# A change to a kernel

A Trainium2 kernel in raw Bass. Each change is traced through the code before it is run; then its result is given, and at the end why.

## The inputs

From the reference program:

~~~python
D_MODEL = 1024
BATCH = 1
SEQ = 256
DEPTH = 1
MIX_WIDTH = D_MODEL
SGU_GROUPS = 4
SGU_CH = D_MODEL // 8
SGU_WIDTH = SGU_GROUPS * SGU_CH
CHUNK = 128
DIFF_HEADS = 4
DIFF_QK_DIM = D_MODEL // 16
DIFF_V_DIM = 2 * DIFF_QK_DIM
DIFF_QK_WIDTH = DIFF_HEADS * 2 * DIFF_QK_DIM
DIFF_WIDTH = DIFF_HEADS * DIFF_V_DIM
Q_BLOCK = 128
IN_WIDTH = 2 * SGU_WIDTH + 2 * DIFF_QK_WIDTH + DIFF_WIDTH
MEM_LEN = 256
MEM_HEADS = 4
MEM_HEAD_DIM = D_MODEL // MEM_HEADS
MEM_WIDTH = MEM_HEADS * MEM_HEAD_DIM
N_GROUPS = 4
EXPERTS_PER_GROUP = 8
N_EXPERTS = N_GROUPS * EXPERTS_PER_GROUP
TOP_K = 2
D_EXPERT = D_MODEL // 2
EXPERT_BLOCK = 128
RMS_EPS = 1e-6
LN_EPS = 1e-5
N_MIXERS = 2
ATT_HEADS = 8
ATT_HEAD_DIM = D_MODEL // ATT_HEADS
MOBA_BLOCK = 256
MOBA_TOPK = 3
MOBA_QUERY_CHUNK = 32
MLSTM_HEADS = 8
MLSTM_DV = D_MODEL // MLSTM_HEADS
MLSTM_DQK = MLSTM_DV // 2
MLSTM_CHUNK = 64
GATE_SOFTCAP = 15.0
D_FF = 4 * D_MODEL
N_ATTN_LAYERS = (DEPTH + N_MIXERS - 1) // N_MIXERS
def setup_inputs(seed=0):
    out = dict(first_inputs(seed))
    for name, value in second_inputs(seed + 1).items():
        if name != "x":
            out[name + "_2"] = value
    return out
def setup_inputs(seed=0):
    import zlib
    import numpy as np
    out = dict(_drawn_inputs(seed))
    spreads = {}
    factors = {'sgu_ln_b': 3.914,
     'lambda_k1': 4.558,
     'lambda_q2': 4.616,
     'norm_xq': 2.844,
     'norm_mem': 3.618,
     'b_router_group': 50.016,
     'b_router_expert': 30.916,
     'norm_ffn': 3.055}
    for name, (base, spread) in spreads.items():
        noise = np.random.default_rng([zlib.crc32(name.encode()), seed]).standard_normal(out[name].shape)
        drawn = base * np.exp(spread * noise) if base else spread * noise
        out[name] = __import__('jax').numpy.asarray(drawn.astype(out[name].dtype))
    for name, factor in factors.items():
        out[name] = (out[name] * factor).astype(out[name].dtype)
    return out
~~~

## The kernel

This version passes the check below. Parts that the changes do not touch are left out, as marked.

~~~python
import math
import concourse.bass as bass
from concourse import mybir
F32 = mybir.dt.float32
I32 = mybir.dt.int32
F32R = mybir.dt.float32r
BF16 = mybir.dt.bfloat16
ALU = mybir.AluOpType
ACT = mybir.ActivationFunctionType
AX = mybir.AxisListType.X
P = 128
PIECE = 4096
# ... lines 13 to 15 left out
TILE = 8192
FOUR = 4
# ... lines 18 to 21 left out
class Count:
    def __init__(self, nc, name, order):
        self.sem = nc.alloc_semaphore(name)
        self.value = {}
        self.made = 0
        for key in order:
            self.value[key] = len(self.value) + 1
    def at(self, key):
        return self.sem, self.value[key]
    def inc(self, key):
        self.made += 1
        assert self.value[key] == self.made, key
        return self.sem, 1
class Chain:
    def __init__(self, nc, name):
        self.sem = nc.alloc_semaphore(name)
        self.made = 0
    def inc(self):
        self.made += 1
        return self.sem, 1
    def last(self):
        return self.sem, self.made
class Banks:
    def __init__(self, nc, plan, prefix):
        turn, kept, self.bank = list(range(8)), {}, {}
        uses = [[] for _ in range(8)]
        for word in plan.split():
# ... lines 49 to 62 left out
    def freed(self, name):
        return self.free[self.bank[name]].at(name)
    def inc(self, name):
        return self.free[self.bank[name]].sem, 1
# ... lines 67 to 69 left out
class Loads:
    def __init__(self, nc):
        self.nc, self.sems = nc, {}
    def inc(self, name):
        if name not in self.sems:
            self.sems[name] = self.nc.alloc_semaphore("load_" + name)
        return self.sems[name], 16
    def after(self, name, n):
        return self.inc(name)[0], 16 * n
class Handoffs:
    AHEAD = 3
    def __init__(self, nc, prefix):
        names = ("onehot", "route", "piece", "xT_even", "xT_odd", "turned", "routeT", "gate_up_first", "gate_up", "silu", "hidden",
                 "hidden_turned", "hiddenT", "down", "slot_weight", "y_high", "y", "scattered")
        self.sems = {name: nc.alloc_semaphore(prefix + name) for name in names}
        for name in names:
            nc.gpsimd.sem_inc(self.sems[name], self.AHEAD)
    def at(self, name, experts):
        return self.sems[name], experts + self.AHEAD
    def inc(self, name):
        return self.sems[name], 1
# ... lines 91 to 104 left out
mt2@4 mt3@5 mo2@6 mo3@7 fT00@4 fT01@5 logT0@6 fT10@4 fT11@5 logits@6 logT1@7
# ... lines 106 to 109 left out
pT00@4 pT01@5 pT10@6 pT11@7 +v0.0 +v0.1 -v0.0 -v0.1 q0 r1 k0 q1 s0 s1 k1 q2 t0 t1 s2 s3 k2 a0 a1
q3 t2 t3 s4 s5 k3 a2 a3 +v1.0@4 +v1.1@5 t4 t5 s6 s7 +o.0.0@0 +o.0.1@1 +o.1.0@2 +o.1.1@3 -v1.0 -v1.1
a4@6 a5@7 t6@4 t7@5 a6@6 a7@7 -o.0.0 -o.0.1 -o.1.0 -o.1.1
fT00@4 fT01@5 fT10@6 fT11@7 f0 f1 r2 f2 f3 f4 f5 f6 f7 f8 f9 f10 f11 f12 f13 f14@0 f15@7
+y.0.0@0 +y.0.1@1 +y.1.0@2 +y.1.1@3
"""
def build_program(nc, a, out):
    _, S, D = a["x"].shape
    NH = S // P
    KC = D // P
# ... lines 120 to 126 left out
    NE = a["b_router_expert"].shape[1]
    EPG = NE // NG
    DE = a["w_down"].shape[2] * P // D
# ... lines 130 to 133 left out
    assert (S, D, M, CHUNK, DE, KC, NH) == (256, 1024, 256, 128, 512, 8, 2)
    HALF = KC // 2
# ... lines 136 to 139 left out
    PE, DVE, SC, POOL, SP = nc.tensor, nc.vector, nc.scalar, nc.gpsimd, nc.sync
    at = -(-nc.sbuf_base // 32) * 32
# ... lines 142 to 157 left out
    gains = nc.alloc_sbuf_tensor("gains", [P, 6, KC], F32)
    small = nc.alloc_sbuf_tensor("small", [P, 128], F32)
    pos = nc.alloc_sbuf_tensor("pos", [P, NH, NE + PAD], F32)
# ... lines 161 to 179 left out
    lanes2, parts2 = pieces(3, 4, 5, 6), weight_parts("w2", slot_at(0), slot_at(0) + 2 * TILE)
    parts2.append([rounded(f"w2_{part}2", UNIT, slot_at(7) + k * TILE) for k, part in enumerate(("high", "low"))])
    def columns(w, i):
        return w.rearrange("(c p) n -> p c n", p=P)[:, :, 256 * i:256 * (i + 1)]
    def half_rows(w, j, i):
        return w.rearrange("(c p) n -> p c n", p=P)[:, HALF * i:HALF * (i + 1), 512 * j:512 * (j + 1)]
# ... lines 186 to 201 left out
    second = {
        "v0.0": half_rows(w_qkv, 4, 0), "v0.1": half_rows(w_qkv, 4, 1), "q0": columns(w_qkv, 0),
# ... lines 204 to 208 left out
    for i in range(NF):
        second[f"f{i}"] = columns(w_up2, i)
    for i in range(NF):
        second[f"y{i}"] = row_pair(w_down2, i)
    order1, order2 = list(first), list(second)
    w_first, w_second = a["w_gate_up_first"], a["w_gate_up_second"]
    def buffers(order, alone, three_from=None):
        of, before, held, turn, turns = {}, {}, {}, 0, (0, 1)
# ... lines 217 to 223 left out
    buffer1, buffer2 = buffers(order1, {"om3": "qm3"}, "km0"), buffers(order2, {"o3": None})
    w_down = a["w_down"]
    loads = Loads(nc)
    lane1_sem = [nc.alloc_semaphore(f"first_lane{i}") for i in range(len(lanes1))]
    lane2_sem = [nc.alloc_semaphore(f"second_lane{i}") for i in range(len(lanes2))]
    slot_sem = [nc.alloc_semaphore(f"expert_slot{i}") for i in range(RING)]
    high1 = Count(nc, "first_high", order1)
    split1 = Count(nc, "first_split", order1)
# ... lines 232 to 240 stand in the diff
    bank1 = Banks(nc, FIRST_BANKS, "first_")
    consts = Count(nc, "constants", ("zero", "ones", "half", "ident", "dist", "alibi", "iota", "tri1", "tri", "rank"))
# ... lines 243 to 249 left out
    turned = Count(nc, "turned", [f"hT{h}{c}" for h in range(2) for c in range(2)] + ["rh"]
                   + [f"memT{h}{c}" for h in range(2) for c in range(2)]
                   + ["sguw", "oT0", "oT1"]
                   + [f"{t}{h}{c}" for t in ("xqT", "fT", "pT") for h in range(2) for c in range(2)] + ["r1"]
                   + [f"eT{h}{c}" for h in range(2) for c in range(2)] + ["r2"])
    norm_wide = Count(nc, "norm_wide", ("h0", "h1", "r10", "r11", "r20", "r21"))
    z_gained = Count(nc, "final_gained", ("columns", 0, 1))
# ... lines 257 to 264 stand in the diff
    exped = Count(nc, "exped", [u for u in heads if u[0] != "m"])
    softened = Count(nc, "softened", heads)
# ... lines 267 to 289 left out
    G_MIX, G_XQ, G_MEM, G_FFN, G_PRE2, G_FFN2 = range(6)
# ... lines 291 to 339 left out
    wr = R[:, 0:KC * NR].rearrange("p (c n) -> p c n", c=KC)
# ... lines 341 to 358 left out
    def open_bank(plan, name):
        if before := plan.before(name):
            PE.wait_ge(*before)
        return banks[plan.bank[name]]
# ... lines 363 to 365 left out
    def three(o, lhs, rhs, start, stop):
        (lh, ll), (rh, rl) = lhs, rhs
# ... lines 368 to 374 stand in the diff
        order = [(n, k) for n in range(2) for k in range(KC)]
        if ready:
            order.sort(key=lambda nk: nk[1] // HALF)
        for n, k in order[pairs]:
# ... lines 379 to 384 stand in the diff
            last.then_inc(*unit.inc(u))
    def rows(u, plan, split, unit, early, parts, buffer, x, into, first_row, n_rows, closing, ready=None,
             halves=(0, 1), row_ready=None, closed=None):
        if not row_ready:
            PE.wait_ge(*split.at(u))
        w = [t[:, :].rearrange("p (c n) -> p c n", c=n_rows) for t in parts[buffer[0][u]]]
        for h in halves:
            if ready:
                PE.wait_ge(*ready[h])
            for j, name in enumerate(into[h]):
                for c in range(n_rows):
                    f = first_row + c
                    if row_ready and h == halves[0]:
                        PE.wait_ge(*row_ready[c])
                    last = three(banks[plan.bank[name]][:, :], [t[:, f, h * P:(h + 1) * P] for t in x],
                                 [t[:, c, 512 * j:512 * (j + 1)] for t in w], f == 0, closing and c == n_rows - 1)
                if closed and closing and j == 0:
                    last.then_inc(*closed.inc(name))
            last.then_inc(*(early.inc(u) if h == 0 else unit.inc(u)))
    def turn(plan, tag, ready, count_tag=None, src=XN, halves=(0, 1)):
        s = src.rearrange("t h (c p) -> t h c p", p=P)
        for h in halves:
            for r in ready[h]:
                PE.wait_ge(*r)
            for c4 in range(2):
                bank = open_bank(plan, f"{tag}{h}{c4}")
                for c in range(4):
                    last = PE.transpose(bank[:, c * P:(c + 1) * P], s[:, h, 4 * c4 + c, :], ident[:, :])
                last.then_inc(*turned.inc(f"{count_tag or tag}{h}{c4}"))
    def round_high(u, order, lanes, lane_sem, parts, buffer, high, unit):
        n = order.index(u)
        SC.wait_ge(lane_sem[n % len(lanes)], 16 * (n // len(lanes) + 1))
        if buffer[1][u]:
            SC.wait_ge(*unit.at(buffer[1][u]))
        SC.activation(parts[buffer[0][u]][0][:, :], lanes[n % len(lanes)], ACT.Copy).then_inc(*high.inc(u))
    def evacuate(plan, name, dst, scale=1.0, func=None):
# ... lines 421 to 427 stand in the diff
            for c in range(4):
                k = 4 * c4 + c
# ... lines 430 to 435 stand in the diff
    def scale_half(tag, h, dst, src):
        SC.wait_ge(*rstd.at(f"{tag}{h}"))
        SC.activation(dst[:, h, 512:1024], src[:, h, 512:1024], ACT.Copy, scale=stat(tag, h)).then_inc(*rows_s.inc(f"{tag}{h}"))
    def take_low(u, order, lanes, parts, buffer, high, split):
        n = order.index(u)
# ... lines 441 to 456 stand in the diff
        DVE.wait_ge(*squares.at(name))
        DVE.tensor_scalar(r, r, RMS_EPS, None, ALU.add).then_inc(*meansq.inc(name))
        DVE.wait_ge(*rstd.at(name))
        DVE.tensor_scalar(dst[:, h, 0:512], src[:, h, 0:512], r, None, ALU.mult).then_inc(*rows_v.inc(name))
# ... lines 461 to 470 left out
    def load_row(name, src):
        SP.dma_start(bc[:, :], src.partition_broadcast(P).rearrange("q l n -> q (l n)")).then_inc(*loads.inc(name))
    def first_sync():
# ... lines 474 to 481 left out
        for half, name in enumerate(("sgu_ln_g", "sgu_ln_b")):
            SP.dma_start(bc[:, 512 * half:512 * (half + 1)],
# ... lines 484 to 490 left out
        for i in (G_MEM, G_XQ, G_FFN, G_PRE2, G_FFN2):
# ... lines 492 to 499 left out
        for n in range(2):
            w = (6 + 3 * n) % RING
            for i, src in enumerate((w_first, w_second, w_down)):
                if src is not w_down:
                    SP.wait_ge(*split1.at(last_in[w + i]))
                elif n == 0:
# ... lines 506 to 508 left out
                SP.dma_start(ring[:, (w + i) * PIECE:(w + i + 1) * PIECE], src[n]).then_inc(slot_sem[w + i], 16)
        SP.wait_ge(*unit1.at("om3"))
    def first_gpsimd():
        POOL.memset(ident[:, :], 0.0).then_inc(*consts.inc("zero"))
        POOL.memset(ones[:, :], 1.0).then_inc(*consts.inc("ones"))
        POOL.memset(minus_half, -0.5).then_inc(*consts.inc("half"))
# ... lines 515 to 552 left out
    def first_tensor():
        def f(u, x, ready=(), pairs=slice(0, 2 * KC)):
            features(u, bank1, split1, unit1, parts1, buffer1, x, ready, pairs)
        def r(u, x, into, first_row, n_rows, closing, ready=None, halves=(0, 1)):
            rows(u, bank1, split1, unit1, early1, parts1, buffer1, x, into, first_row, n_rows, closing, ready, halves)
        def out_rows(tag, x, unit, ready=None, halves=(0, 1)):
            into = [[f"{tag}.{h}.{j}" for j in range(2)] for h in range(NH)]
            if unit == 0:
# ... lines 561 to 563 left out
            r(f"{tag}{unit}", x, into, 2 * unit, 2, unit == 3, ready, halves)
# ... lines 565 to 567 left out
        def diff_scores(u):
# ... lines 569 to 573 left out
            for i, name in enumerate((f"s{u}a", f"s{u}b")):
                rows_ = slice(i * DQK, (i + 1) * DQK)
# ... lines 576 to 621 left out
        def logits_turned(h):
            PE.wait_ge(*bank1.freed(f"fT{h}0"))
            PE.wait_ge(*bank1.freed(f"fT{h}1"))
            bank = open_bank(bank1, f"logT{h}")
            for k in range(KC):
                last = PE.matmul(bank[0:NR, 0:P], wr[:, k, :], XT[:, k, h * P:(h + 1) * P], start=k == 0,
                                 stop=k == KC - 1)
# ... lines 629 to 642 left out
        def mem_apply(h):
            pT = scratch(h).rearrange("p (k q) -> p k q", q=S)
# ... lines 645 to 649 left out
            for c in range(2):
                for kb in range(M // P):
                    o = h * MHD + c * P
                    last = PE.matmul(bank[:, c * S:(c + 1) * S], vm[:, kb, o:o + P], pT[:, kb, :],
# ... lines 654 to 656 left out
        turn(bank1, "hT", [(loads.after(f"x{h}", 1),) for h in range(NH)], src=X)
        open_pair("v")
        for half in range(2):
            u = f"v.{half}"
            rows(u, bank1, split1, unit1, early1, parts1, buffer1, hT, [["v.0"], ["v.1"]], 4 * half, 4, half == 1,
                 [bank1.freed(f"hT{h}{half}") for h in range(NH)],
                 row_ready=[row_split.at(f"{u}{c}") for c in range(3)] + [split1.at(u)])
        f("u0", hT)
        bank = open_bank(bank1, "rh")
# ... lines 666 to 670 left out
        turn(bank1, "memT", [(rows_v.at(f"mem{h}"), rows_s.at(f"mem{h}")) for h in range(NH)], src=memX)
        f("q0", hT)
        PE.wait_ge(*loads.after("sgu", 4))
        bank = open_bank(bank1, "sguw")
# ... lines 675 to 679 left out
        r("val.0", hT, [["val.0"], ["val.1"]], 0, 4, False, halves=(0,))
        diff_scores(0)
        r("val.0", hT, [["val.0"], ["val.1"]], 0, 4, False, halves=(1,))
# ... lines 683 to 695 left out
        f("km0", memT, pairs=slice(0, KC))
# ... lines 697 to 699 left out
        f("km0", memT, pairs=slice(KC, 2 * KC))
# ... lines 701 to 716 left out
        f("km3", memT, pairs=slice(0, 11))
        o_turn(0)
        f("km3", memT, pairs=slice(11, 2 * KC))
        PE.wait_ge(*bank1.freed("oT0"))
        out_rows("out", mixedT, 2, halves=(0,))
# ... lines 722 to 727 left out
        for half in range(2):
# ... lines 729 to 776 left out
        bank = open_bank(bank1, "ranks")
# ... lines 778 to 784 left out
    def first_scalar():
        def high(u):
            round_high(u, order1, lanes1, lane1_sem, parts1, buffer1, high1, unit1)
# ... lines 788 to 797 left out
        def feature_out(u, dst, scale=1.0, func=None):
# ... lines 799 to 959 left out
        SC.dma_start(wr, a["w_router"].rearrange("p (c n) -> p c n", c=KC)).then_inc(*loads.inc("router"))
# ... lines 961 to 964 left out
        def token_chunks(h):
            SC.wait_ge(*turned.at(f"fT{h}1"))
# ... lines 967 to 970 left out
            last.then_inc(*bank1.inc(f"fT{h}1"))
# ... lines 972 to 992 left out
    def first_vector():
# ... lines 994 to 1078 left out
        def token_chunks(h):
            DVE.wait_ge(*turned.at(f"fT{h}0"))
            DVE.tensor_tensor(XT[:, 0:4, h * P:(h + 1) * P],
                              banks[bank1.bank[f"fT{h}0"]][:, :].rearrange("p (c t) -> p c t", c=4),
                              gains[:, G_FFN, 0:4].unsqueeze(2).to_broadcast([P, 4, P]),
                              ALU.mult).then_inc(*bank1.inc(f"fT{h}0"))
# ... lines 1085 to 1144 left out
        turned_lows(bank1, "memT", 0, memT, G_MEM)
# ... lines 1146 to 1162 left out
        for n in range(NH):
            DVE.wait_ge(*sgu_high.at(n))
            o = slice(n * P, (n + 1) * P)
# ... lines 1166 to 1191 left out
        for qb in range(NH):
# ... lines 1193 to 1196 left out
            o = slice(qb * P, (qb + 1) * P)
# ... lines 1198 to 1209 left out
        turned_lows(bank1, "xqT", 0, xqT, G_XQ)
        turned_lows(bank1, "xqT", 1, xqT, G_XQ)
# ... lines 1212 to 1243 left out
    def over_groups(dst, sel, h):
        return DVE.tensor_tensor(dst.rearrange("p (g e) -> p g e", g=NG),
                                 sel[:, h, :].unsqueeze(1).to_broadcast([P, NG, EPG]),
                                 hot_g[:, h, :].unsqueeze(2).to_broadcast([P, NG, EPG]), ALU.mult)
    def choose_experts():
        def wide(ap, n):
            return ap.to_broadcast([P, NH, n])
        def first_max_a(hot, top_, src, n):
            DVE.wait_ge(*own_v.last())
            DVE.tensor_reduce(top_, src, AX, ALU.max).then_inc(*own_v.inc())
        def first_max_b(hot, top_, src, n):
            DVE.tensor_tensor(hot, src, wide(top_, n), ALU.is_equal).then_inc(*own_v.inc())
# ... lines 1256 to 1297 left out
        DVE.scalar_tensor_tensor(out=el2, in0=hot1, scalar=-3.0e38, in1=el, op0=ALU.mult, op1=ALU.add).then_inc(*own_v.inc())
# ... lines 1299 to 1312 left out
    def find_places():
        DVE.wait_ge(*logits_mm.at("ranks"))
        place = pos[:, :, 0:NE]
        ranks = banks[bank1.bank["ranks"]]
        DVE.scalar_tensor_tensor(out=place, in0=ranks[:, 0:2 * NE].rearrange("p (h n) -> p h n", h=NH), scalar=1.0,
# ... lines 1318 to 1349 left out
    XTE = [arena[i][:, 0:KC * FOUR * SLOTS].rearrange("p (c s) -> p c s", c=KC) for i in (2, 0)]
# ... lines 1351 to 1363 left out
    NPIECES = KC // 2
    K4 = DE // P
    def gather(q, four, p, bank, width=FOUR * SLOTS):
# ... lines 1367 to 1375 left out
        last.then_inc(*q.inc("piece"))
# ... lines 1377 to 1388 left out
    def gate_up(q, n, place, buffer, e, half, chunks_=range(KC // 2)):
        xs = XTE[buffer][:, :, e * SLOTS:(e + 1) * SLOTS]
        wgu = piece(place).rearrange("p (c m n) -> p m c n", c=KC // 2, m=2)
        for c in chunks_:
            k = half * KC // 2 + c
            for t in range(JT):
                last = PE.matmul(GU[t * SLOTS:(t + 1) * SLOTS, 0:NGU], xs[:, k, :],
                                 wgu[:, :, c, t * (DE // JT):(t + 1) * (DE // JT)], start=k == 0, stop=k == KC - 1,
                                 tile_position=(0, t * SLOTS), skip_group_check=True)
        if KC // 2 - 1 in chunks_:
            last.then_inc(*q.inc("gate_up" if half else "gate_up_first"))
        return last
    def turn_hidden(q, n):
        PE.wait_ge(*q.at("hidden", n + 1))
        PE.wait_ge(*q.at("hiddenT", n))
# ... lines 1404 to 1414 stand in the diff
                                 wd[:, k, (t ^ odd) * NY:((t ^ odd) + 1) * NY], start=k == 0, stop=k == K4 - 1,
                                 tile_position=(0, t * SLOTS), skip_group_check=True)
            if half_read and k == K4 // 2 - 1:
                last.then_inc(half_read, 1)
        last.then_inc(*q.inc("down"))
# ... lines 1420 to 1432 left out
    def xT_even_out(q, four, p, buffer, gate_up_read, width=FOUR * SLOTS):
        SC.wait_ge(*q.at("piece", NPIECES * four + p + 1))
        SC.wait_ge(*q.at("gate_up", gate_up_read))
        for c in range(2):
            k = 2 * p + c
            last = SC.activation(XTE[buffer][:, k, 0:width], GATH[:, c * width:(c + 1) * width], ACT.Copy,
                                 scale=gain_ffn[:, k:k + 1])
        last.then_inc(*q.inc("xT_even"))
    def silu_out(q, n):
        SC.wait_ge(*q.at("gate_up", n + 1))
        SC.wait_ge(*q.at("hidden", n))
        SC.activation(SILU, GU[:, 0:DE // JT], ACT.Silu).then_inc(*q.inc("silu"))
    def hiddenT_out(q, n):
        SC.wait_ge(*q.at("hidden_turned", n + 1))
        SC.wait_ge(*q.at("down", n))
        SC.activation(HT[:, 0:HCH * P], MISC[:, 256:256 + HCH * P], ACT.Copy).then_inc(*q.inc("hiddenT"))
    def y_high_out(q, n, b, odd, turned_, scattered, halves_done=None):
        SC.wait_ge(*q.at("down", n + 1))
        SC.wait_ge(*q.at("scattered", scattered))
        SC.wait_ge(*q.at("slot_weight", turned_))
        for i in range(JT):
            p, t = slice(i * SLOTS, (i + 1) * SLOTS), i ^ odd
            last = SC.activation(Y[t][0][p, :], DN[p, 0:NY], ACT.Copy, scale=SLOT_WEIGHT[p, b, t:t + 1])
            if halves_done and i == 0:
                last.then_inc(halves_done, 1)
        last.then_inc(*q.inc("y_high"))
    def build_onehots(q, e, width, places, pieces_read):
        DVE.wait_ge(*q.at("piece", pieces_read))
# ... lines 1461 to 1483 left out
    def xT_odd_out(q, four, p, buffer, bank, gate_up_read, width=FOUR * SLOTS):
        DVE.wait_ge(*q.at("piece", NPIECES * four + p + 1))
        DVE.wait_ge(*q.at("gate_up", gate_up_read))
        wide = [P, 2, width]
        DVE.tensor_tensor(XTE[buffer][:, 2 * p:2 * p + 2, 0:width],
# ... lines 1489 to 1501 left out
    def y_low_out(q, n, b, odd, halves_done=None, first_low=None):
        for i in range(JT):
# ... lines 1504 to 1507 left out
            p, t = slice(i * SLOTS, (i + 1) * SLOTS), i ^ odd
# ... lines 1509 to 1513 left out
    def load_piece(place, src, sem):
        SP.dma_start(piece(place), src).then_inc(sem, 16)
    def expert_of(src, e):
        return src[bass.ds(e, 1), :, :].rearrange("o p n -> (o p) n")
# ... lines 1518 to 1525 left out
    def landed(n):
        own = places_of(n)
        return [16 * sum(LOADS_OF.get(m, (1, 1, 1))[part] for m in range(n + 1) for part, p in enumerate(places_of(m))
                         if p == place) for place in own]
    def piece(place):
        return extra[:, :] if place == EXTRA else ring[:, place * PIECE:(place + 1) * PIECE]
# ... lines 1532 to 1536 left out
    def tensor_step(n):
        s, four, buffer, pair, odd = n % FOUR, n // FOUR, n // FOUR % 2, n // 2, n % 2
        b = pair % 3
        first, second, dn = places_of(n)
        value_first, value_second, value_dn = landed(n)
# ... lines 1542 to 1544 left out
        PE.wait_ge(place_sem[first], value_first)
# ... lines 1546 to 1548 left out
        PE.wait_ge(*q.at("routeT", n + 1))
        if n == 1:
            gate_up(q, n, first, buffer, s, 0, (0, 1)).then_inc(quarters, 1)
# ... lines 1552 to 1559 stand in the diff
            gate_up(q, n, second, buffer, s, 1)
        for p in pieces_at(n):
            if p % 2:
                gather_odd(q, four + 1, p)
        if not odd:
            scatter(q, n, n, (b + 2) % 3, 0, False)
        turn_hidden(q, n)
        if not odd:
# ... lines 1568 to 1575 stand in the diff
            if p % 2 == 0:
                xT_even_out(q, four + 1, p, (four + 1) % 2, FOUR * four)
        silu_out(q, n)
        hiddenT_out(q, n)
        y_high_out(q, n, pair % 3, n % 2, pair * 2 + 2, pair)
    def vector_step(n):
        s, four, pair, odd = n % FOUR, n // FOUR, n // 2, n % 2
        b = pair % 3
        if odd:
# ... lines 1585 to 1590 left out
        routeT_out(q, n + 1, (b + odd) % 3, 1 - odd, pair + odd - 2, GU)
        if s == FOUR - 1 and four + 2 < NE // FOUR:
            build_onehots(q, FOUR * (four + 2), FOUR, iota, NPIECES * (four + 2))
# ... lines 1594 to 1604 stand in the diff
            load_piece(first, w_first[n], place_sem[first])
            load_piece(second, w_second[n], place_sem[second])
            load_piece(dn, w_down[n], place_sem[dn])
        elif n == 3:
            SP.wait_ge(*vgain.at(1))
            load_piece(dn, w_down[n], place_sem[dn])
            SP.wait_ge(quarters, 1)
            load_half(first, w_first[n], 0)
            SP.wait_ge(*q.at("gate_up_first", 1))
            load_half(first, w_first[n], 1)
            SP.wait_ge(quarters, 2)
            load_half(second, w_second[n], 0)
# ... lines 1617 to 1623 stand in the diff
            SP.wait_ge(quarters, 3)
            load_half(second, w_second[n], 0)
            SP.wait_ge(*q.at("gate_up_first", 2))
            load_half(second, w_second[n], 1)
            SP.wait_ge(quarters, 4)
            load_half(dn, w_down[n], 0)
            SP.wait_ge(*q.at("gate_up", 2))
            load_half(dn, w_down[n], 1)
        else:
# ... lines 1633 to 1641 stand in the diff
            PE.wait_ge(*rows_low.at(h))
        first, second, dn = places_of(0)
        gather(q, 0, 0, GATH)
        gather(q, 0, 1, DN)
        PE.wait_ge(place_sem[first], 16)
        PE.wait_ge(*bank1.freed("ranks"))
        PE.wait_ge(*q.at("xT_even", 1))
        gate_up(q, 0, first, 0, 0, 0, (0, 1)).then_inc(quarters, 1)
        gather(q, 0, 2, GATH)
        PE.wait_ge(*q.at("xT_odd", 1))
        gate_up(q, 0, first, 0, 0, 0, (2, 3))
        gather(q, 0, 3, DN)
        PE.wait_ge(*q.at("xT_even", 2))
        PE.wait_ge(place_sem[second], 16)
        gate_up(q, 0, second, 0, 0, 1, (0, 1)).then_inc(quarters, 1)
        turn_route(q, 0, 0, 0, 1, MISC)
        PE.wait_ge(*q.at("xT_odd", 2))
        gate_up(q, 0, second, 0, 0, 1, (2, 3))
        gather_even(q, 1, 0)
        PE.wait_ge(*q.at("routeT", 1))
# ... lines 1662 to 1668 stand in the diff
        silu_out(q, 0)
        hiddenT_out(q, 0)
        xT_even_out(q, 1, 0, 1, 0)
        y_high_out(q, 0, 0, 0, 2, 0)
# ... lines 1673 to 1693 left out
    LAST = NE // 2 - 1
    last_rows_high, last_rows_low = nc.alloc_semaphore("last_rows_high"), nc.alloc_semaphore("last_rows_low")
# ... lines 1696 to 1704 stand in the diff
    take_low("v0.0", order2, lanes2, parts2, buffer2, high2, split2)
    def load_second(u):
        n = order2.index(u)
        if n >= len(lanes2):
            SP.wait_ge(*split2.at(order2[n - len(lanes2)]))
        c = second[u].shape[1]
        SP.dma_start(lanes2[n % len(lanes2)].rearrange("p (c n) -> p c n", c=c),
                     second[u]).then_inc(lane2_sem[n % len(lanes2)], 16)
    SP.wait_ge(*q.at("down", NE - 3))
    for u in order2[0:2]:
        load_second(u)
    SP.wait_ge(*q.at("gate_up_first", NE - 2))
    for u in order2[2:4]:
        load_second(u)
    SP.wait_ge(*q.at("gate_up", NE - 1))
    load_row("norm_final", a["norm_final"].rearrange("(l n) -> l n", l=1))
    SP.wait_ge(*q.at("down", NE - 2))
    for u in order2[4:6]:
        load_second(u)
    for u in order2[6:8]:
        load_second(u)
    engines = (PE, DVE, SC, POOL, SP)
    for engine in engines:
# ... lines 1728 to 1730 left out
    spill_sem = [nc.alloc_semaphore(f"spill_weights{i}") for i in range(3)]
    spill_iota_sem = nc.alloc_semaphore("spill_iota")
    SPILL_GATE, SPILL_DOWN = 7, 2
    passes = S // SLOTS - 1
    def spill_sync(e, n):
        SP.wait_ge(*sq.at("down", n))
        for place, src, sem in ((SPILL_GATE, w_first, spill_sem[0]), (SPILL_GATE + 1, w_second, spill_sem[1]),
                                (SPILL_DOWN, w_down, spill_sem[2])):
            load_piece(place, expert_of(src, e), sem)
    def spill_tensor(n):
# ... lines 1741 to 1751 left out
        gate_up(sq, n, SPILL_GATE, 0, 0, 0)
        gate_up(sq, n, SPILL_GATE + 1, 0, 0, 1)
# ... lines 1754 to 1757 left out
        down(sq, n, piece(SPILL_DOWN), 0)
        scatter(sq, n + 1, 2 * n + 2, 0, 0, False)
        scatter(sq, n + 1, 2 * n + 2, 0, 1, True)
    def spill_scalar(n):
# ... lines 1762 to 1765 left out
        y_high_out(sq, n, 0, 0, 2 * n + 2, n)
# ... lines 1767 to 1775 left out
    last_pair_scattered = nc.alloc_semaphore("last_pair_scattered")
    rows_cleared = nc.alloc_semaphore("rows_cleared")
    with nc.If(spill > 0):
        scatter(q, NE, NE, LAST % 3, 0, False)
        scatter(q, NE, NE, LAST % 3, 1, False, last_pair_scattered)
        for engine in engines:
# ... lines 1782 to 1796 left out
        for engine in engines:
# ... lines 1798 to 1802 left out
    tokens0_scattered = nc.alloc_semaphore("tokens0_scattered")
    scatter(q, NE, NE, LAST % 3, 0, False, tokens0_scattered, (last_rows_low, 1))
    scatter(q, NE, NE, LAST % 3, 1, True)
    bank2 = Banks(nc, SECOND_BANKS, "second_")
    xT2 = [chunks(rounded("xT_high", 2048, arena_at + 2 * TILE)), chunks(rounded("xT_low", 2048, slot_at(2)))]
# ... lines 1808 to 1817 left out
    stored = nc.alloc_semaphore("stored")
    def second_sync():
        load_second(order2[8])
        SP.wait_ge(*z_gained.at(1))
        load_row("mix_post", a["norm_mix_post_2"])
        for u in order2[9:25]:
# ... lines 1824 to 1826 left out
        for u in order2[25:]:
            load_second(u)
        for h in range(NH):
            for j in range(2):
                o = slice(512 * j, 512 * (j + 1))
# ... lines 1832 to 1834 left out
    def second_gpsimd():
# ... lines 1836 to 1841 left out
        rsqrt("pre0", stat("pre", 0))
        rsqrt("pre1", stat("pre", 1))
# ... lines 1844 to 1854 stand in the diff
                for h in halves:
                    for j in range(2):
                        open_bank(bank2, f"{tag}.{h}.{j}")
            r(f"{tag}{unit}", x, into, 2 * unit, 2, unit == of - 1, halves=halves, closed=closed2)
# ... lines 1859 to 1875 left out
        def own_apply(h):
            pT = scratch(h)
# ... lines 1878 to 1882 left out
            hd = slice(h * DH2, (h + 1) * DH2)
            PE.matmul(bank[:, 0:S], v2[:, 0, hd], pT[:, 0:S], start=True, stop=False)
            PE.matmul(bank[:, P:S], v2[:, 1, hd], pT[:, S:S + P], start=False, stop=True).then_inc(*applied.inc(f"a{h}"))
# ... lines 1886 to 1888 left out
        def turn_sum(tag, h, src, ready, count_tag):
            for c4 in range(2):
                PE.wait_ge(*ready[c4])
                bank = open_bank(bank2, f"{tag}{h}{c4}")
                for c in range(4):
                    o = (4 * c4 + c) * P
                    last = PE.transpose(bank[:, c * P:(c + 1) * P], src[:, h, o:o + P], ident[:, :])
                last.then_inc(*turned.inc(f"{count_tag}{h}{c4}"))
# ... lines 1897 to 1900 left out
                last = PE.transpose(bank[:, h * P:(h + 1) * P], wide[r][:, h * P:(h + 1) * P], ident[:, :])
            last.then_inc(*turned.inc(r))
# ... lines 1903 to 1911 stand in the diff
        f("q1", xT2)
        own_scores(0)
        own_scores(1)
        f("k1", xT2)
        f("q2", xT2)
# ... lines 1917 to 1920 left out
        f("k2", xT2)
        own_apply(0)
        own_apply(1)
        f("q3", xT2)
# ... lines 1925 to 1928 left out
        f("k3", xT2)
# ... lines 1930 to 1932 left out
        r("v1.0", xT2, [["v1.0"], ["v1.1"]], 0, 4, False)
# ... lines 1934 to 1937 left out
        r("v1.1", xT2, [["v1.0"], ["v1.1"]], 4, 4, True)
# ... lines 1939 to 1954 left out
        out_rows("o", o_parts, 2, 4, (1,))
        out_rows("o", o_parts, 3, 4, (1,))
# ... lines 1957 to 1963 stand in the diff
            PE.wait_ge(*sq_low.at(i))
            out_rows("y", hid, i, NF)
    def second_scalar():
        def high(u):
            round_high(u, order2, lanes2, lane2_sem, parts2, buffer2, high2, unit2)
# ... lines 1969 to 1976 left out
        def z_squares(name, h, src, dump, s):
            square_sum(src[:, h, :], tok(dump)[:, h, :], f"{name}{h}", s)
# ... lines 1979 to 2006 left out
        SC.wait_ge(*q.at("scattered", NE // 2))
        z_copy(3)
# ... lines 2009 to 2015 stand in the diff
            z_squares("zr", h, XN, arena[3], small[:, 16 + 2 * h:17 + 2 * h])
        high("q0")
# ... lines 2018 to 2063 left out
        high("f0")
        for h, whole in ((0, early2), (1, unit2)):
            SC.wait_ge(*closed2.at(f"o.{h}.0"))
            part_square("a", h, 0, f"o.{h}.0")
# ... lines 2068 to 2074 stand in the diff
            square_sum(X[:, h, :], XN[:, h, :], f"pre{h}", stat("pre", h))
        high("f2")
        norm_row("r2")
# ... lines 2078 to 2085 left out
        for h, whole in ((0, early2), (1, unit2)):
# ... lines 2087 to 2090 left out
    def second_vector():
        def low(u):
            take_low(u, order2, lanes2, parts2, buffer2, high2, split2)
        def gained(tag, into, h, names):
            s = small[:, 16 + 2 * h:18 + 2 * h]
            for j in range(2):
                o = slice(512 * j, 512 * (j + 1))
# ... lines 2098 to 2101 left out
                DVE.tensor_tensor(into[:, h, o], banks[bank2.bank[names[j]]][:, :], bc[:, o],
# ... lines 2103 to 2112 left out
        def features_out(u, dst, scale):
            DVE.wait_ge(*unit2.at(u))
            DVE.wait_ge(*bank2.freed("r1"))
            DVE.scalar_tensor_tensor(out=dst, in0=banks[bank2.bank[u]][:, :].rearrange("p (n t) -> p n t", t=S),
# ... lines 2117 to 2158 left out
        def add_post(tag, h, of):
            DVE.wait_ge(*rstd.at(f"{tag}{h}"))
            for j in range(2):
                o = slice(512 * j, 512 * (j + 1))
# ... lines 2163 to 2165 left out
        def value_out(j, h):
            DVE.wait_ge(*(early2 if h == 0 else unit2).at(f"v{j}.1"))
# ... lines 2168 to 2170 left out
        def norm_kept(i):
            if i >= 2:
                DVE.wait_ge(*sq_high.at(i - 2))
            DVE.wait_ge(*unit2.at(f"f{i}"))
# ... lines 2175 to 2179 left out
        def squared_low(i):
            DVE.wait_ge(*sq_high.at(i))
            o = slice(512 * i, 512 * (i + 1))
# ... lines 2183 to 2186 left out
        DVE.tensor_tensor(gains[:, G_PRE2, :], gains[:, G_PRE2, :], gains[:, G_FINAL, :],
                          ALU.mult).then_inc(*z_gained.inc("columns"))
        DVE.wait_ge(*q.at("scattered", NE // 2))
        DVE.tensor_scalar(XN[:, 1, 0:512], banks[2][:, :], 1.0, None, ALU.mult).then_inc(*bank2.inc("z2"))
# ... lines 2191 to 2197 stand in the diff
        z_gain(0)
        z_gain(1)
# ... lines 2200 to 2253 left out
        low("f0")
# ... lines 2255 to 2258 left out
        add_post("a", 0, "o")
        gained("a", XN, 1, ["o.1.0", "o.1.1"])
# ... lines 2261 to 2267 stand in the diff
            DVE.wait_ge(*squares.at(f"pre{h}"))
            DVE.tensor_scalar(r, r, RMS_EPS, None, ALU.add).then_inc(*meansq.inc(f"pre{h}"))
# ... lines 2270 to 2296 left out
def kernel(**inputs):
# ... lines 2298 to 2310 left out
    for name, rows_ in (("w_gate_up_first", slice(0, middle)), ("w_gate_up_second", slice(middle, None))):
        laid[name] = np.stack([by_partition(np.concatenate([g[rows_], u[rows_]], axis=1)) for g, u in zip(w_gate, w_up)])
    laid["w_down"] = np.stack([by_partition(w) for w in np.asarray(inputs["w_down"])[0]])
# ... lines 2314 to 2321 left out
~~~

## The check

Each version is built for the chip and then run in the instruction-level simulator with its race detector on. The run must end, and the outputs must be finite and agree with the reference within bounds. A version can fail by a data race, a semaphore race, a deadlock, NaN or inf, wrong values, a read of memory that it has not written, or a refusal by the build. The simulator fills memory that was never written with NaN and refuses most reads of bytes that still belong to an earlier tile. The race detector takes semaphore waits and drains, with what follows from them, as order. Queue order serves between TensorE's matmuls and transposes, except in the row-tile case below; on another engine it does not order a compute instruction's write after an earlier compute instruction's read, whatever the distance. It also counts as data races, when nothing orders them, two engines on one PSUM bank and 32-partition quadrant, reads included; two matmuls from different row tiles of one tiling mode into one bank and quadrant; and two Pool instructions in which different Q7 cores both read or both write the same 16 partitions, the cores being counted from each operand's start partition. A wait on an engine's compute instruction covers its earlier compute instructions. Most reads of SBUF or PSUM bytes last written under another tensor's name are refused, padding included.

## Change 1, to the kernel above

~~~diff
--- before.py
+++ after.py
@@ -232,9 +232,11 @@
     unit1 = Count(nc, "first_multiplied", order1)
     row_high = Count(nc, "first_row_high", [f"{u}{c}" for u in ("v.0", "v.1") for c in range(3)])
     row_split = Count(nc, "first_row_split", [f"{u}{c}" for u in ("v.0", "v.1") for c in range(3)])
+    chunks_after = {"v0.0": "pT00", "f0": "eT10"}
     early1 = Count(nc, "first_tokens0", [u for u in order1 if u[:2] in ("v.", "va", "ou", "vm", "om")])
     high2 = Count(nc, "second_high", order2)
-    split2 = Count(nc, "second_split", order2)
+    split2 = Count(nc, "second_split", [n for u in order2
+                                        for n in [u] + [f"{chunks_after[u]}.{c}" for c in range(3) if u in chunks_after]])
     unit2 = Count(nc, "second_multiplied", order2)
     closed2 = Count(nc, "second_first_bank", [f"{t}.{h}.0" for t in "oy" for h in range(2)])
     early2 = Count(nc, "second_tokens0", [u for u in order2 if u[0] in "voy"])
@@ -257,8 +259,8 @@
     t_high = Count(nc, "turned_high", [f"hT{h}{c}" for c in range(2) for h in range(2)]
                    + [f"memT{h}{c}" for h in (1, 0) for c in range(2)]
                    + [f"xqT{h}{c}" for h in range(2) for c in range(2)]
-                   + [f"pT{h}{c}" for c in range(2) for h in range(2)]
-                   + [f"eT{h}{c}" for h in range(2) for c in range(2)])
+                   + [f"pT00.{c}" for c in range(3)] + [f"pT{h}{c}" for c in range(2) for h in range(2)]
+                   + ["eT00", "eT01"] + [f"eT10.{c}" for c in range(3)] + ["eT10", "eT11"])
     heads = [f"d{u}" for u in range(8)] + [f"m{h}" for h in range(MH)] + [f"a{h}" for h in range(H2)]
     scored = Count(nc, "scored", heads)
     negmax = Count(nc, "negmax", heads)
@@ -368,7 +370,7 @@
         PE.matmul(o, lh, rh, start=start, stop=False, skip_group_check=True)
         PE.matmul(o, lh, rl, start=False, stop=False, skip_group_check=True)
         return PE.matmul(o, ll, rh, start=False, stop=stop, skip_group_check=True)
-    def features(u, plan, split, unit, parts, buffer, x, ready=(), pairs=slice(0, 2 * KC)):
+    def features(u, plan, split, unit, parts, buffer, x, ready=(), pairs=slice(0, 2 * KC), chunk_ready=None):
         PE.wait_ge(*split.at(u))
         w = [t[:, :].rearrange("p (c n) -> p c n", c=KC) for t in parts[buffer[0][u]]]
         bank = open_bank(plan, u) if pairs.start == 0 else banks[plan.bank[u]]
@@ -379,6 +381,8 @@
             if ready and n == 0 and k % HALF == 0:
                 for name in ready[k // HALF]:
                     PE.wait_ge(*plan.freed(name))
+            if chunk_ready and n == 0 and k < HALF:
+                PE.wait_ge(*chunk_ready[k])
             last = three(bank[:, n * S:(n + 1) * S], [t[:, k, n * P:(n + 1) * P] for t in w],
                          [t[:, k, :] for t in x], (n, k) == (0, 0) if ready else k == 0, k == KC - 1)
         if pairs.stop == 2 * KC:
@@ -421,7 +425,7 @@
         SC.activation(dst, banks[plan.bank[name]][:, :], func or ACT.Copy, scale=scale).then_inc(*plan.inc(name))
     def evacuate_part(plan, name, dst):
         SC.activation(dst, banks[plan.bank[name]][:, 0:dst.shape[1]], ACT.Copy).then_inc(*plan.inc(name))
-    def turned_highs(plan, tag, h, dst, gain, count_tag=None, groups=(0, 1)):
+    def turned_highs(plan, tag, h, dst, gain, count_tag=None, groups=(0, 1), by_chunk=False):
         for c4 in groups:
             name = f"{count_tag or tag}{h}{c4}"
             SC.wait_ge(*turned.at(name))
@@ -430,6 +434,8 @@
                 last = SC.activation(dst[:, k, h * P:(h + 1) * P],
                                      banks[plan.bank[f"{tag}{h}{c4}"]][:, c * P:(c + 1) * P], ACT.Copy,
                                      scale=gains[:, gain, k:k + 1])
+                if by_chunk and c4 == 0 and c < 3:
+                    last.then_inc(*t_high.inc(f"{name}.{c}"))
             last.then_inc(*t_high.inc(name))
     def square_sum(src, dump, name, s):
         SC.activation(dump, src, ACT.Square, scale=ROOT_D, accum_out=s).then_inc(*squares.inc(name))
@@ -441,16 +447,22 @@
         DVE.wait_ge(*high.at(u))
         p = parts[buffer[0][u]]
         DVE.tensor_tensor(p[1][:, :], lanes[n % len(lanes)], p[0][:, :].bitcast(F32), ALU.subtract).then_inc(*split.inc(u))
-    def turned_lows(plan, tag, h, dst, gain, count_tag=None, groups=(0, 1)):
+    def turned_lows(plan, tag, h, dst, gain, count_tag=None, groups=(0, 1), chunk_low=None):
         high, low = dst
         for c4 in groups:
-            DVE.wait_ge(*t_high.at(f"{count_tag or tag}{h}{c4}"))
+            name, by_chunk = f"{count_tag or tag}{h}{c4}", chunk_low and c4 == 0
+            if not by_chunk:
+                DVE.wait_ge(*t_high.at(name))
             for c in range(4):
+                if by_chunk:
+                    DVE.wait_ge(*t_high.at(f"{name}.{c}" if c < 3 else name))
                 k = 4 * c4 + c
                 o = slice(h * P, (h + 1) * P)
                 last = DVE.scalar_tensor_tensor(
                     out=low[:, k, o], in0=banks[plan.bank[f"{tag}{h}{c4}"]][:, c * P:(c + 1) * P],
                     scalar=gains[:, gain, k:k + 1], in1=high[:, k, o].bitcast(F32), op0=ALU.mult, op1=ALU.subtract)
+                if by_chunk and c < 3:
+                    last.then_inc(*chunk_low.inc(f"{name}.{c}"))
             last.then_inc(*plan.inc(f"{tag}{h}{c4}"))
     def mean_and_scale(tag, h, dst, src):
         name, r = f"{tag}{h}", stat(tag, h)
@@ -1404,11 +1416,13 @@
         for i in range(HCH):
             last = PE.transpose(MISC[:, 256 + i * P:256 + (i + 1) * P], HID[:, i * P:(i + 1) * P], ident[:, :])
         last.then_inc(*q.inc("hidden_turned"))
-    def down(q, n, weights, odd, half_read=None):
+    def down(q, n, weights, odd, half_read=None, all_landed=None):
         PE.wait_ge(*q.at("hiddenT", n + 1))
         PE.wait_ge(*q.at("y", n))
         wd = weights.rearrange("p (c n) -> p c n", n=D)
         for k in range(K4):
+            if all_landed and k == K4 // 2:
+                PE.wait_ge(*all_landed)
             o = (k % HCH) * P + (k // HCH) * SLOTS
             for t in range(JT):
                 last = PE.matmul(DN[t * SLOTS:(t + 1) * SLOTS, 0:NY], HT[:, o:o + SLOTS],
@@ -1552,8 +1566,13 @@
             gate_up(q, n, first, buffer, s, 0, (2, 3))
         else:
             gate_up(q, n, first, buffer, s, 0)
+        if n == NE - 1:
+            PE.wait_ge(quarters, 4 + 16)
+            gate_up(q, n, second, buffer, s, 1, (0, 1))
         PE.wait_ge(place_sem[second], value_second)
-        if n == 1:
+        if n == NE - 1:
+            gate_up(q, n, second, buffer, s, 1, (2, 3))
+        elif n == 1:
             gate_up(q, n, second, buffer, s, 1, (0, 1)).then_inc(quarters, 1)
             gate_up(q, n, second, buffer, s, 1, (2, 3))
         else:
@@ -1568,8 +1587,12 @@
             scatter(q, n, n, (b + 2) % 3, 1, True)
         if n + 1 < NE:
             turn_route(q, n + 1, (b + odd) % 3, 1 - odd, pair + odd + 1, GU)
-        PE.wait_ge(place_sem[dn], value_dn)
-        down(q, n, piece(dn), odd)
+        if n == NE - 1:
+            PE.wait_ge(down_half, 1 + 16)
+            down(q, n, piece(dn), odd, all_landed=(place_sem[dn], value_dn))
+        else:
+            PE.wait_ge(place_sem[dn], value_dn)
+            down(q, n, piece(dn), odd)
     def scalar_step(n):
         four, pair = n // FOUR, n // 2
         for p in pieces_at(n):
@@ -1594,11 +1617,11 @@
         if odd:
             y_low_out(q, n, b, 1)
     place_sem = slot_sem + [nc.alloc_semaphore("expert_extra")]
-    quarters = nc.alloc_semaphore("first_experts_quarters")
-    first_down_half = nc.alloc_semaphore("first_down_half")
-    def load_half(place, src, half):
+    quarters = nc.alloc_semaphore("first_experts_quarters_last_half")
+    down_half = nc.alloc_semaphore("down_half_last_half")
+    def load_half(place, src, half, landed_sem=None):
         words = slice(half * PIECE // 2, (half + 1) * PIECE // 2)
-        SP.dma_start(piece(place)[:, words], src[:, words]).then_inc(place_sem[place], 16)
+        SP.dma_start(piece(place)[:, words], src[:, words]).then_inc(landed_sem or place_sem[place], 16)
     def expert_loads(n):
         first, second, dn = places_of(n)
         if n == 2:
@@ -1617,7 +1640,7 @@
             SP.wait_ge(*q.at("gate_up", 1))
             load_half(second, w_second[n], 1)
         elif n == 4:
-            SP.wait_ge(first_down_half, 1)
+            SP.wait_ge(down_half, 1)
             load_half(first, w_first[n], 0)
             SP.wait_ge(*q.at("down", 1))
             load_half(first, w_first[n], 1)
@@ -1633,9 +1656,17 @@
             SP.wait_ge(*q.at("down", n - 3))
             load_piece(first, w_first[n], place_sem[first])
             SP.wait_ge(*q.at("gate_up_first", n - 2))
-            load_piece(second, w_second[n], place_sem[second])
+            if n == NE - 1:
+                load_half(second, w_second[n], 0, quarters)
+                load_half(second, w_second[n], 1)
+            else:
+                load_piece(second, w_second[n], place_sem[second])
             SP.wait_ge(*q.at("gate_up", n - 2))
-            load_piece(dn, w_down[n], place_sem[dn])
+            if n == NE - 1:
+                load_half(dn, w_down[n], 0, down_half)
+                load_half(dn, w_down[n], 1)
+            else:
+                load_piece(dn, w_down[n], place_sem[dn])
     def tensor_begin():
         for h in range(NH):
             PE.wait_ge(*rows_s.at(f"ffn{h}"))
@@ -1662,7 +1693,7 @@
         turn_hidden(q, 0)
         turn_route(q, 1, 0, 1, 1, GU)
         PE.wait_ge(place_sem[dn], 16)
-        down(q, 0, piece(dn), 0, first_down_half)
+        down(q, 0, piece(dn), 0, down_half)
     def scalar_begin():
         for p in (0, 2):
             xT_even_out(q, 0, p, 0, 0)
@@ -1696,9 +1727,8 @@
     tensor_step(NE - 1)
     silu_out(q, NE - 1)
     hiddenT_out(q, NE - 1)
+    y_high_out(q, NE - 1, LAST % 3, 1, NE, LAST, last_rows_high)
     round_high("v0.0", order2, lanes2, lane2_sem, parts2, buffer2, high2, unit2)
-    y_high_out(q, NE - 1, LAST % 3, 1, NE, LAST, last_rows_high)
-    round_high("v0.1", order2, lanes2, lane2_sem, parts2, buffer2, high2, unit2)
     y_low_out(q, NE - 2, LAST % 3, 0)
     hidden_out(q, NE - 1)
     y_low_out(q, NE - 1, LAST % 3, 1, last_rows_high, last_rows_low)
@@ -1844,11 +1874,11 @@
         rsqrt("y0", small[:, 16:17])
         rsqrt("y1", small[:, 18:19])
     def second_tensor():
-        def f(u, x, ready=()):
-            features(u, bank2, split2, unit2, parts2, buffer2, x, ready)
-        def r(u, x, into, first_row, n_rows, closing, ready=None, halves=(0, 1), closed=None):
+        def f(u, x, ready=(), chunk_ready=None):
+            features(u, bank2, split2, unit2, parts2, buffer2, x, ready, chunk_ready=chunk_ready)
+        def r(u, x, into, first_row, n_rows, closing, ready=None, halves=(0, 1), closed=None, row_ready=None):
             rows(u, bank2, split2, unit2, early2, parts2, buffer2, x, into, first_row, n_rows, closing, ready, halves,
-                 closed=closed)
+                 row_ready, closed)
         def out_rows(tag, x, unit, of, halves=(0, 1)):
             into = [[f"{tag}.{h}.{j}" for j in range(2)] for h in range(NH)]
             if unit == 0:
@@ -1903,9 +1933,12 @@
         for h in range(NH):
             turn_sum("pT", h, XN, [bank2.freed(f"z{2 * h + j}") for j in range(2)], "pT")
         open_pair("v0")
-        for half in range(2):
-            r(f"v0.{half}", xT2, [["v0.0"], ["v0.1"]], 4 * half, 4, half == 1,
-              [bank2.freed(f"pT{h}{half}") for h in range(NH)])
+        v0 = [["v0.0"], ["v0.1"]]
+        PE.wait_ge(*split2.at("v0.0"))
+        r("v0.0", xT2, v0, 0, 4, False, halves=(0,),
+          row_ready=[split2.at(f"pT00.{c}") for c in range(3)] + [bank2.freed("pT00")])
+        r("v0.0", xT2, v0, 0, 4, False, [None, bank2.freed("pT10")], halves=(1,))
+        r("v0.1", xT2, v0, 4, 4, True, [bank2.freed(f"pT{h}1") for h in range(NH)])
         f("q0", xT2)
         turn_norms("r1")
         f("k0", xT2)
@@ -1957,7 +1990,11 @@
         for h in range(NH):
             turn_sum("fT", h, X, [added.at(f"a{h}{j}") for j in range(2)], "eT")
         for i in range(NF):
-            f(f"f{i}", xT2, (("fT00", "fT10"), ("fT01", "fT11")) if i == 0 else ())
+            if i == 0:
+                f("f0", xT2, (("fT00",), ("fT01", "fT11")),
+                  [split2.at(f"eT10.{c}") for c in range(3)] + [bank2.freed("fT10")])
+            else:
+                f(f"f{i}", xT2)
             if i == 1:
                 turn_norms("r2")
         for i in range(NF):
@@ -2009,7 +2046,10 @@
         SC.wait_ge(*z_gained.at("columns"))
         for c4 in range(2):
             for h in range(NH):
-                turned_highs(bank2, "pT", h, xT2[0], G_PRE2, groups=(c4,))
+                turned_highs(bank2, "pT", h, xT2[0], G_PRE2, groups=(c4,),
+                             by_chunk=(h, c4) == (0, 0))
+            if c4 == 0:
+                high("v0.1")
         for h in range(NH):
             SC.wait_ge(*bank2.freed(f"z{2 * h}"))
             SC.wait_ge(*bank2.freed(f"z{2 * h + 1}"))
@@ -2068,7 +2108,7 @@
             SC.wait_ge(*whole.at("o3"))
             part_square("a", h, 1, f"o.{h}.1")
         turned_highs(bank2, "fT", 0, xT2[0], G_FFN2, "eT")
-        turned_highs(bank2, "fT", 1, xT2[0], G_FFN2, "eT")
+        turned_highs(bank2, "fT", 1, xT2[0], G_FFN2, "eT", by_chunk=True)
         high("f1")
         for h in range(NH):
             SC.wait_ge(*added.at(f"a{h}1"))
@@ -2191,7 +2231,8 @@
         DVE.wait_ge(*z_gained.at("columns"))
         for c4 in range(2):
             for h in range(NH):
-                turned_lows(bank2, "pT", h, xT2, G_PRE2, groups=(c4,))
+                turned_lows(bank2, "pT", h, xT2, G_PRE2, None, (c4,),
+                            split2 if (h, c4) == (0, 0) else None)
             if c4 == 0:
                 low("v0.1")
         DVE.wait_ge(*loads.after("norm_final", 1))
@@ -2261,7 +2302,8 @@
         add_post("a", 1, "o")
         for c4 in range(2):
             for h in range(NH):
-                turned_lows(bank2, "fT", h, xT2, G_FFN2, "eT", groups=(c4,))
+                turned_lows(bank2, "fT", h, xT2, G_FFN2, "eT", (c4,),
+                            split2 if (h, c4) == (1, 0) else None)
         low("f1")
         for h in range(NH):
             r = stat("pre", h)
~~~

### Trace

1. The hunks in order.
- Counts: `split2` gains `pT00.0..2` after `v0.0` and `eT10.0..2` after `f0`; `t_high` gains the same names before `pT00` and `eT10`.
- `features`: optional `chunk_ready` waits for k < HALF.
- `turned_highs`: ScalarE increments `t_high` per chunk c < 3 when `by_chunk` and c4 == 0.
- `turned_lows`: VectorE waits per chunk on `t_high`, increments `chunk_low` per chunk. Both functions read the same PSUM bank.
- `down`: optional `all_landed` wait at k == K4 // 2.
- `tensor_step`, n == NE-1: waits `quarters` ≥ 20 and `down_half` ≥ 17, splits `gate_up` and `down`.
- Semaphores renamed; `load_half` takes `landed_sem`.
- `expert_loads`, n == NE-1: `second` and `dn` loaded in halves, first halves counted on `quarters` and `down_half`.
- ScalarE tail: `round_high("v0.0")` moves after `y_high_out`; `round_high("v0.1")` leaves.
- `second_tensor`: `v0.0` split by token half with `row_ready`; `f0` uses `chunk_ready`.
- `second_scalar`: `by_chunk` for pT00 and eT10; `high("v0.1")` after c4 == 0.
- `second_vector`: `chunk_low=split2` for pT (0,0) and fT (1,0).

2. Do the `Count.inc` assertions hold? `t_high` on ScalarE: the pT loop gives pT00.0, .1, .2, pT00, pT10, then pT01, pT11, matching `[pT{h}{c} for c for h]`. The fT calls give eT00, eT01, then eT10.0-.2, eT10, eT11, the declared list. `split2` on VectorE: `take_low("v0.0")`, then pT00.0-.2, then `low("v0.1")` after c4 == 0; later `low("f0")`, eT10.0-.2, `low("f1")`. The declared order agrees. For c = 3 only the trailing `then_inc` is attached, so no instruction carries two increments. `high2`: v0.0 in the tail, v0.1 in `second_scalar` before `high("q0")`. No assertion trips in the printed lines.

3. PSUM reads of bank pT00. The plan has `pT00@4`. `turn_sum` fills bank 4, columns `c * P:(c + 1) * P`, c = 0..3, all 128 partitions, then increments `turned`. In the old code `DVE.wait_ge(*t_high.at(...pT00))` stood before all four VectorE reads, and that increment rode on the fourth ScalarE activation, so ScalarE had finished with bank 4 before VectorE began.

4. The new sequence, with t the value of `pT00.0` on `t_high`:
- ScalarE c=0 reads bank 4 columns 0:128, raises t.
- ScalarE c=1 reads 128:256, raises t+1; c=2 reads 256:384, t+2; c=3 reads 384:512, t+3. No wait stands between these four.
- VectorE c=0: `DVE.wait_ge(*t_high.at(f"{name}.{c}" if c < 3 else name))` waits for t, then reads `banks[...][:, 0:128]` as `in0`.
- VectorE c=1 waits t+1, c=2 waits t+2, c=3 waits t+3.

5. Is VectorE's c=0 read of bank 4 ordered against ScalarE's c=1, 2, 3 reads of bank 4? The wait for t covers only activation c=0 and earlier ScalarE work. In the other direction `turned_highs` has ScalarE wait only on `turned.at(name)`, a TensorE count, before the loop; it waits on nothing from VectorE inside it. An earlier VectorE wait could close this if it covered ScalarE's activation c=3, directly or through another engine; the printed waits just before are `q.at("scattered", NE // 2)` and `z_gained.at("columns")`, and neither of them covers it. A wait of that kind would also make the per-chunk waits pointless. So VectorE c=0 is unordered with ScalarE c=1..3, VectorE c=1 with c=2..3, VectorE c=2 with c=3. All operands span 128 partitions, so all four quadrants of bank 4 are shared. The Trainium skill, "PSUM — Partial Sum Buffer", states that two different engines on one bank and quadrant collide even read against read and even on disjoint columns, and that guarding goes by bank and quadrant, not by address. The check counts this pairing as a data race, reads included. Finding: an unordered ScalarE/VectorE pair on bank 4.

6. The same pattern at eT10: plan `fT10@6`; ScalarE `turned_highs(bank2, "fT", 1, ..., by_chunk=True)` and VectorE `turned_lows` with (h, c4) == (1, 0) read bank 6 chunk against chunk. A second instance of the fault, later in the program.

7. `quarters` ≥ 4 + 16. Compute increments: two in `tensor_begin`, two at n == 1, total 4. The DMA half at n = NE-1 is issued after `SP.wait_ge(*q.at("gate_up_first", n - 2))`, and SP has earlier passed `SP.wait_ge(quarters, 4)`, so the 16 arrive on top of 4 and only one DMA counts here. Value 20 means the half has landed. Columns: `wgu` is `p (c m n)` with c = 4 over 4096 words, 1024 words per c; chunks (0, 1) read words 0:2048, exactly half 0. The Trainium skill, "DMA: Bandwidth & Descriptors", advises a dedicated semaphore that is 0 at first DMA use; here it holds 4. Whether the builder or simulator refuses that is not decided by the printed lines; it stays a side risk.

8. `down_half` ≥ 1 + 16. One TensorE increment from `down(q, 0, ..., down_half)` at k == 1, consumed by SP at n == 4, then one DMA. `wd` is `p (c n)` with n = 1024, K4 = 4; k = 0, 1 read words 0:2048; `all_landed` comes before k = 2. That matches the halves. The same side risk as step 7 applies.

9. `place_sem` totals. For `second` and `dn` at n = NE-1 one DMA of 16 still lands on `place_sem[place]`, as `load_piece` did, so `landed(n)` gives the same values. `LOADS_OF` is left out. Since TensorE waits on both semaphores, both halves are covered before (2, 3).

10. Moved `round_high("v0.0")`. It now follows `y_high_out`; VectorE runs `y_low_out(NE-1)` then `take_low("v0.0")`, which waits `high2.at("v0.0")`. ScalarE needs nothing from that VectorE instruction first, so no cycle. `high("v0.1")` sits after pT10's highs; `low("v0.1")` waits on it after the c4 == 0 lows; TensorE's `turn_sum` does not depend on it. Its buffer wait `buffer[1][u]` comes from left-out lines, as do the helpers `slot_at` and `weight_parts` that place `parts2`.

11. TensorE `v0.0`. `row_ready` skips the inner weight wait, and `PE.wait_ge(*split2.at("v0.0"))` replaces it. h=0 chunk c waits `split2.at("pT00.c")`, raised by the low write, which followed the high write through `t_high`; c=3 waits `bank2.freed("pT00")`. The second call uses `ready[1] = freed("pT10")` and raises `unit2`; the first raises `early2`; each once. The SBUF reads of `xT2` are ordered.

12. `f0`. Order sorted by `k // HALF`: at k=0 it waits `freed("fT00")`, each k < 4 waits eT10.k or `freed("fT10")`, k=4 waits fT01 and fT11. `x[:, k, :]` covers both token halves, and both are waited for before the read.

13. Weighing. The count orders, half loads and TensorE waits close on printed lines. The bank 4 pairing of steps 4-5 lacks an ordering on every schedule, and bank 6 repeats it. The DMA increments on semaphores that already hold compute counts come earlier in the program and could draw a refusal or a semaphore complaint, but each value is unambiguous by steps 7-8. The expected first failure is a data race on PSUM bank 4 between ScalarE's `turned_highs` reads and VectorE's `turned_lows` reads of pT00.

Verdict before the run: it fails with a data race (chance of passing: 4 in 100).

### Result

The version failed with a data race.

~~~text
PsumBankConflict: PSUM bank conflict (core 0): DVE READ(bank4) and the earlier Activation READ(bank4) both use PSUM bank 4, partitions 0-31, and nothing orders them: the earlier instruction is Activation instruction #348 and engine DVE is only synchronized with Activation instructions through #345.
Prior Instruction I-8020 : ACT Activation out=[dt.float32r@xT_high_5876_set+768:[[2048, 128], [1, 128]]] in=[dt.float32@bank4_set+384:[[512, 128], [1, 128]], 0, dt.float32@gains_set+35:[[48, 128], [1, 1]], 0] func=ActivationFunctionType.Copy  update:S[turned_high]++1
Current Instruction I-8360 : DVE TensorScalarPtr wait:S[turned_high]>=13 out=[dt.float32r@xT_low_5877_set:[[2048, 128], [1, 128]]] in=[dt.float32@bank4_set:[[512, 128], [1, 128]], dt.float32@gains_set+32:[[48, 128], [1, 1]], dt.float32@xT_high_5876_set:[[2048, 128], [1, 128]]] op0=AluOpType.mult reverse0=False op1=AluOpType.subtract reverse1=False apply_transpose=False is_tensor_scalar_addr=False is_scalar_tensor_tensor=True is_tensor_tensor_scan=False negate_second_output=False  update:S[second_split]++1
~~~

## Trying a fix

Step 5 found this fault. DVE's low of chunk 0 waits `turned_high` >= 13, which is `pT00.0`, and reads bank 4, while ACT's chunk 3 high (`bank4_set+384`, instruction #348) is ordered only through #345. Step 6 names the same slip at `eT10` on bank 6.

~~~diff
--- before.py
+++ after.py
@@ -452,9 +452,6 @@
         for c4 in groups:
             name, by_chunk = f"{count_tag or tag}{h}{c4}", chunk_low and c4 == 0
-            if not by_chunk:
-                DVE.wait_ge(*t_high.at(name))
+            DVE.wait_ge(*t_high.at(name))
             for c in range(4):
-                if by_chunk:
-                    DVE.wait_ge(*t_high.at(f"{name}.{c}" if c < 3 else name))
                 k = 4 * c4 + c
                 o = slice(h * P, (h + 1) * P)
~~~

VectorE now waits for ScalarE's fourth read before its first, at bank 4 and at bank 6, and TensorE still gets chunks 0 to 2 through `split2` and the fourth through `bank2.freed`. Every counter keeps its order and total; the chunk values of `t_high` merely go unwaited. No new wait cycle arises, since ScalarE's four highs need nothing from these lows. The remaining risk is a later fault hidden so far, in left-out lines, in the half loads or in the moved `v0.1` rounding; it seems modest. Chance of passing: 86 in 100.

The patched version passed the check.

The run confirms that the whole-bank wait cures the race on bank 4. The same line covers bank 6, which no run tested alone; the patched version was not run on a chip. The patch gives up the chunk-by-chunk handover from ScalarE to VectorE and keeps the one to TensorE through `split2`. The `by_chunk` increments of `t_high` stay, with no printed line waiting on them.

## Why change 1 failed

The rule comes from the Trainium skill, "PSUM — Partial Sum Buffer": two engines must not use one bank and quadrant unordered, even read against read on different columns.

Before the change, `DVE.wait_ge(*t_high.at(...))` stood ahead of all four reads, and its count rode on the fourth activation.

A chip would be harmed when the reads overlap in time: that page gives `PSUM_COLLISION`, status 1004, and mostly wrong data for colliding readers (not run).

The trace in hindsight. Steps 4 and 5 decided it: the reported pair, VectorE chunk 0 against ScalarE chunk 3, is among those that step 5 listed. The bank 6 fault of step 6 was not reported; the patched version orders those reads too. The doubt of steps 7, 8 and 13 is settled for the build and simulator: the patched version keeps the DMA increments on `quarters` (4 + 16) and `down_half` (1 + 16) and passes. Steps 9 and 10 rested on left-out lines (`LOADS_OF`, `buffers`, the helpers that place `parts2`) and said so; step 5 argued around left-out VectorE lines.

To carry over. When a whole-bank wait between two engines that use the same PSUM bank is split into per-chunk waits, check that each access of one engine is still ordered, in one direction or the other, against each access of the other engine to that bank and quadrant, reads included; separate columns do not keep them apart.
